# A change to a kernel

A Trainium2 kernel in Tile. Each change is traced through the code before it is run; then its result is given, and at the end why.

## The inputs

From the reference program:

~~~python
D_MODEL = 2048
BATCH = 1
SEQ = 1024
DEPTH = 1
HEAD_DIM = 128
N_Q_HEADS = 8
N_KV_HEADS = 2
GQA_GROUP = N_Q_HEADS // N_KV_HEADS
ATTN_WIDTH = N_Q_HEADS * HEAD_DIM
KV_WIDTH = N_KV_HEADS * HEAD_DIM
WINDOW = 128
BLOCK = 128
SPAN = BLOCK + 2 * WINDOW
N_BUCKETS = 32
MAX_DISTANCE = 128
POOL_SIZES = (2, 4, 8, 16)
N_POOL_GROUPS = len(POOL_SIZES)
POOL_WIDTH = D_MODEL // 2
POOL_GROUP_WIDTH = POOL_WIDTH // N_POOL_GROUPS
SPLIT_WIDTHS = (ATTN_WIDTH, KV_WIDTH, KV_WIDTH, ATTN_WIDTH, POOL_WIDTH, POOL_WIDTH)
SPLIT_POINTS = tuple(int(s) for s in np.cumsum(SPLIT_WIDTHS)[:-1])
IN_WIDTH = int(sum(SPLIT_WIDTHS))
N_BRANCHES = 2
EPS = 1e-6
NEG_INF = -1e30
kernel_name = "hybrid_swa_pool_gated_encoder"
_drawn_inputs = setup_inputs
def setup_inputs(seed: int = 0) -> dict:
    key = jax.random.key(seed)
    ks = jax.random.split(key, 18)
    D = D_MODEL
    nrm = lambda k, shape, s: jax.random.normal(k, shape, jnp.float32) * s
    return {
        "x": nrm(ks[0], (BATCH, SEQ, D), 1.0),
        "c": nrm(ks[1], (BATCH, D), 1.0),
        "rel_bias_table": nrm(ks[2], (N_BUCKETS, N_Q_HEADS), 0.5),
        "w_ada": nrm(ks[3], (DEPTH, D, 3 * D), 0.1 * D ** -0.5),
        "b_ada": nrm(ks[4], (DEPTH, 3 * D), 0.02),
        "pre_norm_g": 1.0 + nrm(ks[5], (DEPTH, D), 0.05),
        "post_norm_g": 1.0 + nrm(ks[6], (DEPTH, D), 0.05),
        "w_in": nrm(ks[7], (DEPTH, D, IN_WIDTH), D ** -0.5),
        "attn_sink": nrm(ks[8], (DEPTH, N_Q_HEADS), 0.5),
        "w_pool_group": nrm(ks[9], (DEPTH, N_POOL_GROUPS, POOL_GROUP_WIDTH, POOL_GROUP_WIDTH),
                            POOL_GROUP_WIDTH ** -0.5),
        "pool_scale": 1.0 + nrm(ks[10], (DEPTH, POOL_WIDTH), 0.1),
        "w_branch_attn": nrm(ks[11], (DEPTH, ATTN_WIDTH, D), ATTN_WIDTH ** -0.5),
        "w_branch_pool": nrm(ks[12], (DEPTH, POOL_WIDTH, D), POOL_WIDTH ** -0.5),
        "w_merge": nrm(ks[13], (DEPTH, D, N_BRANCHES * D), D ** -0.5),
        "b_merge": nrm(ks[14], (DEPTH, N_BRANCHES * D), 0.02),
        "w_out": nrm(ks[15], (DEPTH, D, D), D ** -0.5),
    }
def setup_inputs(seed=0):
    import zlib
    import numpy as np
    out = dict(_drawn_inputs(seed))
    spreads = {}
    factors = {'rel_bias_table': 8.0,
     'b_ada': 2.788,
     'pre_norm_g': 8.0,
     'post_norm_g': 8.0,
     'attn_sink': 8.0,
     'pool_scale': 8.0,
     'w_branch_attn': 5.722,
     'b_merge': 37.48}
    for name, (base, spread) in spreads.items():
        noise = np.random.default_rng([zlib.crc32(name.encode()), seed]).standard_normal(out[name].shape)
        drawn = base * np.exp(spread * noise) if base else spread * noise
        out[name] = __import__('jax').numpy.asarray(drawn.astype(out[name].dtype))
    for name, factor in factors.items():
        out[name] = (out[name] * factor).astype(out[name].dtype)
    return out
~~~

## The kernel

This version passes the check below. Parts that the changes do not touch are left out, as marked.

~~~python
import math
from collections import deque
from contextlib import ExitStack
import numpy as np
import concourse.bass as bass
import concourse.tile as tile
from concourse import mybir
from concourse.masks import make_identity
from concourse._compat import with_exitstack
F32 = mybir.dt.float32
F32R = mybir.dt.float32r
AF = mybir.ActivationFunctionType
# ... lines 13 to 15 left out
DRAM = bass.MemoryType.DRAM
P = 128
S = 1024
D = 2048
KT = D // P
# ... lines 21 to 25 left out
NB = S // P
# ... lines 27 to 29 left out
COL_Q, COL_K, COL_V, COL_GA, COL_U, COL_GP = 0, 1024, 1280, 1536, 2560, 3584
HALF = KT // 2
SEEDED = ("z0", "z1")
MOVING = ("B11", "T3", "T2", "B21", "T4", "T1", "B22")
@with_exitstack
def encoder_layer(ctx: ExitStack, tc: tile.TileContext, x, c, table, w_ada, b_ada, pre_g,
# ... lines 36 to 40 left out
    w_ada, w_in, w_pg, w_ba, w_bp, w_merge, w_out = (
        w[0] for w in (w_ada, w_in, w_pg, w_ba, w_bp, w_merge, w_out))
    def pool(name, bufs=1, **kw):
        return tc.tile_pool(name=name, bufs=bufs, reuse_waits="tile", **kw)
    const = ctx.enter_context(pool("const"))
    big = ctx.enter_context(pool("big", 56))
    wp = ctx.enter_context(pool("wpool"))
    dram = ctx.enter_context(tc.tile_pool(name="dram", bufs=1, space=DRAM))
    psum = ctx.enter_context(tc.tile_pool(name="psum", bufs=4, space=PSUM))
    cnt, pairs_, last_mm, last_lo = [0], [0], [None], [None]
    def uid(s):
        cnt[0] += 1
        return f"{s}_{cnt[0]}"
    def bank(tag, name="b"):
        return psum.tile([P, 512], F32, tag=tag, name=uid(name), bufs=1 if tag in SEEDED else 2)
    def slot(name, dt=F32R, shape=(P, 512)):
        return big.tile(list(shape), dt, tag="big", name=uid(name))
# ... lines 58 to 62 left out
    def placed(f):
        with ExitStack() as order:
            for ins in (last_mm[0], last_lo[0]):
                order.enter_context(tc.issue_after(ins.ins))
            f()
    def add(o, a, b, eng=None):
        (eng or nc.vector).tensor_tensor(o, a, b, ALU.add)
    def sub(o, a, b, eng=None):
        (eng or nc.vector).tensor_tensor(o, a, b, ALU.subtract)
    load = nc.sync.dma_start
    store = nc.sync.dma_start
    side_load = side_store = nc.gpsimd.dma_start
    ident = const.tile([P, P], F32, name="ident")
    make_identity(nc, ident)
    ones = const.tile([P, 1], F32, name="ones")
    nc.vector.memset(ones, 1.0)
    eps_t = const.tile([P, 1], F32, name="eps_t")
    nc.vector.memset(eps_t, EPS)
    sink_t = const.tile([P, NH], F32, name="sink_t")
    cols = const.tile([P, 104], F32, name="cols")
    sc = const.tile([P, KT], F32, name="sc")
    modc = const.tile([P, 2, KT], F32, name="modc")
    rstd = const.tile([P, NB], F32, name="rstd")
    NIN = 4608
    KS = 4
    RAMP = 6
    bias_d = dram.tile([NH, P * LINE], F32, name="bias_d")
    line_d = dram.tile([NH, LINE], F32, name="line_d")
    part_d = dram.tile([NIN + 2 * D, S], F32, name="part_d")
    ramp_d = [dram.tile([256, S], F32, name=f"ramp_d{i}") for i in range(RAMP)]
    proj_d = dram.tile([NIN + 2 * D, S], F32, name="proj_d")
    ya_d = dram.tile([NH * P, S], F32, name="ya_d")
    yp_d = dram.tile([NH * P, S], F32, name="yp_d")
    mp_d = dram.tile([D, S], F32, name="mp_d")
    po_d = dram.tile([S, D], F32, name="po_d")
    m_d = dram.tile([D, S], F32, name="m_d")
# ... lines 99 to 105 stand in the diff
        op[name][j] = (hi, lo)
    def new_op(n=4):
        return {m: [None] * n for m in MOVING}
    def pre_op(j, h1, h2, tmp):
        sub(h1[j][1], h1[j][1], h1[j][0])
        t2 = tmp()
        sub(t2, h2[j][1], h1[j][1])
        return t2
    def fill_op(op, js, h1, h2, t2):
        for j in js:
            put(op, "B11", j, h1[j][0])
            sub(h1[j][0], t2[j], h1[j][0])
        for j in js:
            put(op, "T3", j, h1[j][0])
        for j in js:
            put(op, "T2", j, t2[j])
        for j in js:
            put(op, "B21", j, h2[j][0])
            sub(h2[j][0], h2[j][0], t2[j])
        for name, src in (("T4", lambda j: h2[j][0]), ("T1", lambda j: h1[j][1]),
                          ("B22", lambda j: h2[j][1])):
            for j in js:
# ... lines 128 to 130 left out
    def load_raws(w, n0, row0, js):
        nj = len(js)
        r0 = row0 + ktile(0, js[0]) * P
        rows = w[r0:r0 + 2 * nj * P, n0:n0 + 256].rearrange("(j k p) n -> k p j n", k=2, p=P)
        if nj == 2:
            r = wp.tile([P, 2, 2, 256], F32, tag="raw", name=uid("raw"), bufs=4)
            halves = [r[:, 0], r[:, 1]]
        else:
            halves = [wp.tile([P, 4, 256], F32, tag="raw", name=uid("raw"), bufs=4) for _ in range(2)]
        for kh in range(2):
            load(halves[kh], rows[kh])
        return [[h[:, :, nt * P:(nt + 1) * P] for h in halves] for nt in range(2)]
    def load_parts(ev, part):
        parts = {}
        for blk in ("22", "21", "11", "12"):
            parts[blk] = ev.tile([P, 512], F32, tag="ev", name=uid("part"))
            load(parts[blk], part(blk))
# ... lines 148 to 154 stand in the diff
            hi = wp.tile([P, nj, P], F32R, tag="whi", name=uid("whi"), bufs=4)
            lo = wp.tile([P, nj, P], F32R, tag="wlo", name=uid("wlo"), bufs=4)
            last_lo[0] = split(hi, lo, src)
            return hi, lo
        def product(wts, mov, ps, fresh=False):
            hi, lo = wts
            for n, (w_, m_) in enumerate(((hi, 0), (hi, 1), (lo, 0))):
                for i, j in enumerate(js):
                    last_mm[0] = nc.tensor.matmul(ps, w_[:, i], op[mov][j][m_],
                                                  start=fresh and i == 0 and n == 0,
                                                  stop=i == nj - 1 and n == 2, skip_group_check=True)
        def new(name):
            return evs[0].tile([P, 512], F32, tag="ev", name=uid(name))
        def read(name, blk, ps):
            t = new(name)
            if part is None or name == "u2":
                nc.scalar.activation(t, ps, AF.Copy)
                ps = t
            if part is not None:
                add(t, ps, parts[blk])
            return t
        def result(blk, ps):
            if part is None:
                finish(blk, ps, None, new("c"))
            else:
                finish(blk, ps, parts[blk], parts[blk])
        pairs_[0] += 1
        bx, bz, bv = bank("mm", "X"), bank(SEEDED[pairs_[0] % 2], "Z"), bank("mm", "V")
        product(prep(a11), "B11", bx, True)
        nc.scalar.activation(bz, bx, AF.Copy)
        yield
        s3 = wp.tile([P, nj, P], F32, tag="ws", name=uid("ws"))
        sub(s3, a11, a21)
        product(prep(s3), "T3", bv, True)
# ... lines 189 to 192 left out
        product(prep(a11), "T2", bz)
        u2 = read("u2", "21", bz)
        yield
        product(prep(a12), "B21", bx)
        result("11", bx)
        sub(a12, a12, a11)
        yield
        def t4():
            product(prep(a22), "T4", bv)
            finish("21", bv, u2, u2)
        def t1():
            product(prep(a21), "T1", bz)
            u4 = new("u4")
            nc.scalar.activation(u4, bz, AF.Copy)
            add(p7, p7, u4)
# ... lines 208 to 211 left out
        product(prep(a12), "B22", bz)
        result("12", bz)
        yield
    def block(d, n0):
        def at(blk):
            r0 = n0 + (P if blk[0] == "2" else 0)
            s0 = 512 if blk[1] == "2" else 0
            return d[r0:r0 + P, s0:s0 + 512]
        return at
    def to_dram(dst):
        def finish(blk, ps, addend, res):
            if ps is not None and addend is None:
                nc.scalar.activation(res, ps, AF.Copy)
            elif ps is not None:
# ... lines 226 to 236 stand in the diff
            else:
# ... lines 238 to 243 stand in the diff
                placed(side.popleft())
        late.append(gen)
    def weight_of(n0):
        return (w_in, n0) if n0 < NIN else (w_merge, n0 - NIN)
    mid = ExitStack()
    xa2 = mid.enter_context(pool("xa2"))
    ramp = ExitStack()
    rp = ramp.enter_context(pool("ramp"))
    ev_ctx = ExitStack()
    evs[0] = ev = ev_ctx.enter_context(pool("ev1", 9, side="right"))
    early = ExitStack()
    ep = early.enter_context(pool("early", side="right"))
    rows = ev.tile([P, 512], F32, tag="ev", name="rows")[0:104, 0:P]
    for r0, src in ((0, c[0]), (16, b_ada[0, 0:D]), (32, b_ada[0, D:2 * D]),
# ... lines 258 to 261 left out
    nsink_t = const.tile([P, NH], F32, name="nsink_t")
    nc.vector.tensor_scalar(nsink_t, sink_t, -1.0, None, op0=ALU.mult)
    pr = bank("at")
    nc.tensor.transpose(pr[:, 0:104], rows, ident[0:104, 0:104])
    nc.vector.tensor_copy(cols, pr[:, 0:104])
    nc.scalar.activation(sc, cols[:, 0:16], AF.Silu)
    scz = xa2.tile([P, KT, 32], F32, name="scz")
    nc.vector.memset(scz, 0.0)
    nc.vector.tensor_copy(scz[:, :, 0], sc)
    XT = [rp.tile([P, HALF, 512], F32, name=f"XT{s}") for s in range(2)]
    xts = {}
    def fetch_rows_of_x(s):
        for si in range(4 * s, 4 * s + 4):
            for q in range(4):
                xts[si, q] = slot("xt", F32)
                load(xts[si, q], x[si * P:(si + 1) * P, q * 512:(q + 1) * 512])
    junk = [bank("at", "junk") for _ in range(2)]
    def norm_rows(si):
        ssq = ep.tile([P, 8], F32, tag="ssq", name=f"ssq{si}", bufs=4)
        for q in range(4):
            xt = xts[si, q]
# ... lines 283 to 290 left out
        for q in range(2):
            xt = xts[si, q]
# ... lines 293 to 296 left out
            pt = bank(("mm", SEEDED[si % 2])[q], "XT1")
# ... lines 298 to 321 left out
    def ada_slots(m, queue):
        tiles = []
        for kc in range(KT):
            tiles.append(slot("ada", F32, (P, 2, 256)))
            queue(tiles[kc], w_ada[kc * P:(kc + 1) * P, 0:2 * D].rearrange("p (g n) -> p g n", g=2)
                  [:, :, m * 256:(m + 1) * 256])
        return tiles
    def modulation(m, tiles):
        pv = []
# ... lines 331 to 346 left out
    def modulation_steps(m):
        st_ = {}
        def step(kc):
# ... lines 350 to 355 left out
            at = xa.tile([P, 2, 512], F32, tag="xa", name=uid("ada"))
# ... lines 357 to 371 left out
    ORDER = ([COL_K, COL_V] + [b + i * 256 for i in range(4) for b in (COL_Q, COL_GA)]
# ... lines 373 to 380 left out
    def fill_steps(j):
# ... lines 382 to 384 left out
        def begin():
# ... lines 386 to 389 left out
            put(op, "B11", j, b11)
        def sums():
            t2.append(rp.tile([P, 512], F32, tag="tf", name=uid("tf"), bufs=2))
            sub(b12, b12, b11)
            sub(t2[0], b22, b12)
            sub(b11, t2[0], b11)
        def fourth():
            put(op, "B21", j, b21)
            sub(b21, b21, t2[0])
        return [begin, sums, lambda: put(op, "T3", j, b11), lambda: put(op, "T2", j, t2[0]), fourth,
                lambda: put(op, "T4", j, b21), lambda: put(op, "T1", j, b12), lambda: put(op, "B22", j, b22)]
    def all_of(steps):
        for s_ in steps:
            s_()
    fetch_rows_of_x(0)
    fetch_rows_of_x(1)
    ada = [ada_slots(0, load)]
    raws = [load_raws(*weight_of(ORDER[0]), 0, (0, 1))]
    for si in range(NB):
        norm_rows(si)
    early.close()
    claim((0,))
# ... lines 412 to 431 stand in the diff
        ahead = jj * RAMP + i + 3
# ... lines 433 to 439 stand in the diff
                  if i == RAMP - 1 else None)
    assert not side
    ramp.close()
    pev = ramp.enter_context(pool("rampev", 6))
    for i in range(RAMP):
        ramp_pair(1, i, parts[i], (3, lambda i=i: parts.update({i + 1: load_parts(pev, block(ramp_d[i + 1], 0))}))
                  if i < RAMP - 1 else None)
    flush()
    ramp.close()
    xa = mid.enter_context(pool("xa", 5))
    i = RAMP
    def pass1(n, side, every=(0, 2, 4, 6), then=None):
        nonlocal i
        for m in range(n):
            w, n0 = weight_of(ORDER[i])
            run(strassen(w, n0, 0, range(4), op, to_dram(block(part_d, ORDER[i]))),
                side, every, None, then if m == n - 1 else None)
            i += 1
    gate_ctx = ExitStack()
    gp = gate_ctx.enter_context(pool("gatep"))
    gacc = gp.tile([P, D], F32, name="gacc")
    def gate_step(kc, q):
        qs = slice(q * 1024, (q + 1) * 1024)
        at = xa.tile([P, 1024], F32, tag="xa", name=uid("gada"))
        side_load(at, w_ada[kc * P:(kc + 1) * P, 2 * D + q * 1024:2 * D + (q + 1) * 1024])
        if kc == 0:
            nc.vector.tensor_scalar(gacc[:, qs], at, sc[:, 0:1], None, op0=ALU.mult)
        else:
            nc.vector.scalar_tensor_tensor(gacc[:, qs], at, sc[:, kc:kc + 1], gacc[:, qs],
                                           op0=ALU.mult, op1=ALU.add)
    tab = gp.tile([33, NH], F32, name="tab")
    def bias_lines():
        nc.gpsimd.memset(tab, 1.0)
        side_load(tab[0:32, :], table)
        oh = ev.tile([P, 512], F32, tag="ev", name="oh")[0:33, :]
        side_load(oh, onehot)
        pb = bank("sc")
        nc.tensor.matmul(pb[0:NH, :], tab, oh, start=True, stop=True)
        bl = ev.tile([P, 512], F32, tag="ev", name="bl")[0:NH, :]
        nc.scalar.activation(bl, pb[0:NH, :], AF.Copy)
# ... lines 480 to 501 stand in the diff
        t = [[tile_() for _ in range(2)] for _ in range(2)]
        for k in range(2):
            for h_ in range(2):
                side_load(t[k][h_], w_out[r0 + k * P:r0 + (k + 1) * P, h_ * 1024 + n0:h_ * 1024 + n0 + 512])
        def sums():
            (a11, a21), (a12, a22) = t
            sub(a21, a11, a21)
            sub(a22, a22, a21)
            add(a11, a11, a22)
            sub(a12, a12, a22)
            for n, s_ in enumerate((a11, a21, a12, a22)):
                side_store(ws_d[q][j * P:(j + 1) * P, n * 512:(n + 1) * 512], s_)
        return sums
    def with_sums(steps, first, stride, ns, tile_):
        got = {}
        def begin(f, n):
            got[n] = weight_sums(n, tile_)
            f()
        def end(f, n):
            f()
            got.pop(n)()
        for i_, n in enumerate(ns):
            a, b = first + i_ * stride, first + i_ * stride + 3
            steps[a] = lambda f=steps[a], n=n: begin(f, n)
            steps[b] = lambda f=steps[b], n=n: end(f, n)
        return steps
    steps = [s_ for m in (2, 3) for s_ in modulation_steps(m)]
    steps += [lambda kc=kc, q=q: gate_step(kc, q) for q in range(2) for kc in range(KT)]
    def in_ring():
        if not halves:
            t = xa.tile([P, 2, 512], F32, tag="xa", name=uid("wsum"))
            halves.extend([t[:, 0], t[:, 1]])
# ... lines 534 to 541 stand in the diff
    mid.close()
    ev_ctx.close()
    ev_ctx = ExitStack()
    evs[0] = ev = ev_ctx.enter_context(pool("ev1b", 6, side="right"))
    mid = ExitStack()
    sp = mid.enter_context(pool("src"))
# ... lines 548 to 554 stand in the diff
        side_load(xt, x[si * P:(si + 1) * P, c0:c0 + 512])
        nc.scalar.activation(xt, xt, AF.Copy, scale=rstd[:, si:si + 1])
        return xt
    def turn_x(si, q, xt):
        pt = bank("sc")
        for j in range(4):
            nc.tensor.transpose(pt[:, j * P:(j + 1) * P], xt[:, j * P:(j + 1) * P], ident)
        nc.scalar.activation(H[si // 4][:, 4 * q:4 * q + 4, (si % 4) * P:(si % 4 + 1) * P],
                             pt.rearrange("p (k t) -> p k t", k=4), AF.Copy)
    held = {}
# ... lines 565 to 575 stand in the diff
        t2[j] = pre_op(j, h1, h2, x_tile)
    side.extend(lambda j=j: pre(j) for j in range(4))
    def put_all(o, name, h1, h2, t2):
        for j in range(4):
            src = {"B11": h1[j][0], "T3": h1[j][0], "T2": t2[j], "B21": h2[j][0], "T4": h2[j][0],
                   "T1": h1[j][1], "B22": h2[j][1]}[name]
            put(o, name, j, src)
            if name == "B11":
                sub(h1[j][0], t2[j], h1[j][0])
            elif name == "B21":
                sub(h2[j][0], h2[j][0], t2[j])
    def refill(*h):
        o = new_op()
        part_of = lambda *names: [lambda n=n: put_all(o, n, *h) for n in names]
        return o, {4: part_of("B11")}, part_of("T3", "T2"), {0: part_of("B21"), 1: part_of("T4"),
                                                             3: part_of("T1"), 5: part_of("B22")}
    op2, ahead, before, among = refill(h1, h2, t2)
    pass1(PAIRS - i, side, (0, 1, 3, 4, 6), ahead)
# ... lines 594 to 597 left out
    side = deque()
    def next_pair(every=(0, 1, 3, 4, 6), then=None):
        n = ORDER[pidx[0]]
        w, n0 = weight_of(n)
        run(strassen(w, n0, HALF * P, range(4), op, to_dram(block(proj_d, n)),
                     block(part_d, n)), side, every, None, then)
        pidx[0] += 1
    next_pair(then=among)
    mid.close()
    for _ in range(3):
        next_pair()
    with pool("attn") as ap:
        kv = {}
        def take_kv(kvh, what, halves=(0, 1)):
            if 0 in halves:
                kv[what] = tuple(ap.tile([P, S], F32R, tag=what + n, name=uid(what)) for n in ("hi", "lo"))
            hi, lo = kv[what]
            col = (COL_K if what == "k" else COL_V) + kvh * P
            for s in halves:
                sl = slice(s * 512, (s + 1) * 512)
# ... lines 618 to 625 left out
        qraw, q, bt, g, pr, pv = {}, {}, {}, {}, {}, {}
        LAG_T, LAG_V = 1, 2
        UNITS = [(hp, j) for hp in range(NH // 2) for j in range(NB)]
# ... lines 629 to 637 left out
        def split_q(e):
            hi = ap.tile([P, 512], F32R, tag=f"qhi{e}", name=uid("qhi"))
# ... lines 640 to 653 left out
        def scores(u, e):
# ... lines 655 to 666 left out
            nc.vector.tensor_tensor_reduce(out=p, in0=sps, in1=bt[e][:, off:off + n * P],
                                           scale=-1.0, scalar=nsink_t[:, h:h + 1], op0=ALU.add,
# ... lines 669 to 675 left out
        def turn(u, e):
            _, n = blk(UNITS[u][1])
            if e == 0:
                pv[u] = [ap.tile([P, 3, 2, P], F32R, tag=f"pp{i}", name=uid("pp")) for i in range(2)]
            p = pr.pop((u, e))
            pt = bank("at", "PT")
# ... lines 682 to 684 left out
        def values(u):
# ... lines 686 to 688 left out
            po = bank("at", "PV")[:, 0:2 * P]
# ... lines 690 to 729 left out
    with pool("pool") as pp:
        pooled, sil = {}, {}
        def window(g, w, j):
# ... lines 733 to 752 left out
            hi = pp.tile([P, S], F32R, tag="phi", name=f"phi{i}", bufs=2)
# ... lines 754 to 757 left out
        def mix(g, j):
# ... lines 759 to 771 left out
            for s in range(2):
                sl = slice(s * 512, (s + 1) * 512)
                ps = bank("at")
                for k in range(2):
                    hi, lo = pooled[2 * g + k]
# ... lines 777 to 790 left out
    sp = ysrc.enter_context(pool("ysrc"))
    def y_steps(yd, store_to):
        def get(k, s):
            t = sp.tile([P, 512], F32, tag="y", name=uid("y"), bufs=16)
            load(t, yd[k * P:(k + 1) * P, s * 512:(s + 1) * 512])
            h1, h2, _ = store_to
# ... lines 797 to 811 left out
    evs[0] = ev = ev_ctx.enter_context(pool("ev3", 6, side="right"))
    for b, w in enumerate((w_ba, w_bp)):
# ... lines 814 to 832 left out
        def fetch_gate(i, blk, b=b):
            gt = ev.tile([P, 512], F32, tag="gt", name=uid("gt"), bufs=4)
# ... lines 835 to 839 left out
        for _ in range(4):
            fetch_gate(*wanted.popleft())
        for i in range(8):
            def finish(blk, ps, addend, res, gates=gates, i=i, b=b):
                gt = gates.pop((i, blk))
                if ps is not None and addend is None:
                    nc.vector.tensor_tensor(res, ps, gt, ALU.mult)
                else:
                    if ps is not None:
                        add(res, ps, addend)
                    nc.vector.tensor_tensor(res, res, gt, ALU.mult)
                if b == 0:
                    store(block(mp_d, i * 256)(blk), res)
                else:
# ... lines 854 to 856 left out
                    else:
                        dst = ev.tile([P, 512], F32, tag="pv", name=uid("pv"), bufs=2)
                    load(dst, block(mp_d, i * 256)(blk))
                    add(dst, dst, res)
                    if i >= KS:
                        store(block(m_d, i * 256)(blk), dst)
                    elif blk == "12":
                        merged_sums(i)
                if wanted:
                    fetch_gate(*wanted.popleft())
            if b == 1 and i == 7:
                side.extend([lambda: None] * 3)
                side.extend(lambda j=j: put(op_m, "B11", j, m_t[2 * j, 0]) for j in range(KS))
            run(strassen(w, i * 256, 0, range(4), op, finish), side,
                (0, 2, 4) if b == 0 else range(7))
        flush()
        assert not side
    def mslot(name, dt=F32, shape=(P, 512)):
        return mr.tile(list(shape), dt, tag="mraw", name=uid(name))
# ... lines 876 to 885 stand in the diff
            return
        q, name = queue.popleft()
        tiles = []
        for g in range(0, KS, 2):
            r = wp.tile([P, 2, 512], F32, tag="raw", name=uid("wr"), bufs=4)
            if name[0] == "a":
                r0, n0 = (q // 2 * 8 + 2 * g) * P, (int(name[1]) - 1) * 1024 + q % 2 * 512
                load(r, w_out[r0:r0 + 4 * P, n0:n0 + 512]
                     .rearrange("(j k p) n -> k p j n", k=2, p=P)[int(name[2]) - 1])
            else:
                c0 = SUMS.index(name) * 512
                load(r, ws_d[q][g * P:(g + 2) * P, c0:c0 + 512].rearrange("(j p) n -> p j n", p=P))
            tiles += [r[:, 0], r[:, 1]]
        loaded.append(tiles)
    def prep_wo():
        if not loaded:
# ... lines 902 to 908 stand in the diff
                lo = wp.tile([P, 512], F32R, tag="wlo", name=uid("wlo"), bufs=4)
            split(hi, lo, src)
            ws.append((hi, lo))
        ready.append(ws)
    def product(mov, banks, fresh, by_rows=False):
        ws = ready.popleft()
        load_wo()
        order = [(t, j) for t in range(4) for j in range(KS)] if by_rows else \
            [(t, j) for j in range(KS) for t in range(4)]
        for t, j in order:
            hi, lo = op[mov][j]
            wh, wl = ws[j]
            ts_ = slice(t * P, (t + 1) * P)
            for n, (m_, w_) in enumerate(((hi, wh), (hi, wl), (lo, wh))):
                nc.tensor.matmul(banks[t], m_[:, ts_], w_, start=fresh and j == 0 and n == 0,
                                 stop=j == KS - 1 and n == 2, skip_group_check=True)
        prep_wo()
    def four(tag, bufs=4):
        return [ev.tile([P, 512], F32, tag=tag, name=uid(tag), bufs=bufs) for _ in range(4)]
# ... lines 928 to 951 stand in the diff
        product("B21", bx, False)
# ... lines 953 to 959 stand in the diff
        product("T1", bx, True)
        summed("22", u3, bx)
        fetch_op(4)
        product("T4", bz, False)
        copied("21", bz)
        fetch_op(5)
        product("B22", bx, False)
        summed("12", u2, bx)
        fetch_op(6)
    def put_first(n):
        if n == 0:
            for j in range(KS):
                put(op, "B21", j, m_t[2 * j + 1, 0])
                sub(m_t[2 * j + 1, 0], m_t[2 * j + 1, 0], mt2[j])
        elif n < 5:
            name, k, s = (("T3", 0, 0), ("T1", 0, 1), ("T4", 1, 0), ("B22", 1, 1))[n - 1]
            for j in range(KS):
                put(op, name, j, m_t[2 * j + k, s])
    def later_sums(j):
        b = [[mslot("lm") for _ in range(2)] for _ in range(2)]
        t2 = mslot("lt")
        for k in range(2):
            for s in range(2):
                r0 = (8 + 2 * j + k) * P
                load(b[k][s], m_d[r0:r0 + P, s * 512:(s + 1) * 512])
        sub(b[0][1], b[0][1], b[0][0])
        sub(t2, b[1][1], b[0][1])
        sub(b[0][0], t2, b[0][0])
        sub(b[1][0], b[1][0], t2)
        for name, t in (("T1", b[0][1]), ("T2", t2), ("T3", b[0][0]), ("T4", b[1][0])):
            store(mt_d[name][j * P:(j + 1) * P, :], t)
    later_op = new_op(KS)
    def put_later(n):
        if n < 2:
# ... lines 994 to 1000 stand in the diff
                r0, s = (8 + 2 * j + int(name[1]) - 1) * P, int(name[2]) - 1
                load(t, m_d[r0:r0 + P, s * 512:(s + 1) * 512])
            put(later_op, name, j, t)
    def first_fetch(n):
        put_first(n)
        if n >= 5:
            later_sums(n - 5)
    def new_banks(q):
        sets = [[bank(g, "OUT") for g in SETS[(q + k) % 2]] for k in range(2)]
        return sets
    load_wo()
    load_wo()
    prep_wo()
# ... lines 1014 to 1135 stand in the diff
        'b_merge', 'w_out']
def _bucket_rows():
    rel = np.arange(LINE) - 255
    n = np.abs(rel)
    nf = np.maximum(n, 1).astype(np.float32)
    large = 8 + (np.log(nf / np.float32(8)) / np.float32(math.log(16.0)) * np.float32(8)).astype(np.int32)
    large = np.minimum(large, 15)
    bucket = np.where(rel > 0, 16, 0) + np.where(n < 8, n, large)
    rows = np.zeros((33, LINE), np.float32)
    ok = n <= 128
    rows[bucket[ok], np.arange(LINE)[ok]] = 1.0
    rows[32, ~ok] = NEG
    return rows
def kernel(**inputs):
# ... lines 1150 to 1154 left out
    for name, a in given:
        arrays[f"in_{name}_dram"] = a
        args.append(nc.dram_tensor(f"in_{name}_dram", a.shape, mybir.dt.from_np(a.dtype),
                                   kind="ExternalInput").ap())
    args.append(nc.dram_tensor("out_0_dram", (1, S, D), F32, kind="ExternalOutput").ap())
# ... lines 1160 to 1163 left out
~~~

## The check

Each version is built for the chip and then run in the instruction-level simulator with its race detector on. The run must end, and the outputs must be finite and agree with the reference within bounds. A version can fail by a data race, a semaphore race, a deadlock, NaN or inf, wrong values, a read of memory that it has not written, or a refusal by the build. The simulator fills memory that was never written with NaN and refuses most reads of bytes that still belong to an earlier tile. Tile gives a tile its slot at its first write; tiles of one tag take their slots in the order in which the code first writes them, while other ready work may be reordered; a deadlock over slots is found when the kernel is built.

## Change 1, to the kernel above

~~~diff
--- before.py
+++ after.py
@@ -99,7 +99,6 @@
     pg_d = dram.tile([1, D], F32, name="pg_d")
     ws_d = [dram.tile([KS * P, 4 * 512], F32, name=f"ws_d{q}") for q in range(4)]
     mt_d = {n: dram.tile([KS * P, 512], F32, name=f"mt_{n}") for n in ("T1", "T2", "T3", "T4")}
-    o_d = dram.tile([S, D // 2], F32, name="o_d")
     def put(op, name, j, src):
         hi, lo = op[name][j] or (slot(f"{name}h"), slot(f"{name}l"))
         split(hi, lo, src)
@@ -148,7 +147,7 @@
         return parts
     def strassen(w, n0, row0, js, op, finish, part=None, raws=None, swap=False):
         nj = len(js)
-        raws = raws or load_raws(w, n0, row0, js)
+        raws = raws or fetched.popleft()
         (a11, a12), (a21, a22) = raws
         parts = load_parts(evs[0], part) if callable(part) else part
         def prep(src):
@@ -226,11 +225,14 @@
                 add(res, ps, addend)
             store(dst(blk), res)
         return finish
-    late, evs = [], [None]
+    late, evs, fetched, wanted_w = [], [None], deque(), deque()
+    def fetch_weights():
+        if wanted_w:
+            fetched.append(load_raws(*wanted_w.popleft(), range(4)))
     def flush():
         if late:
             next(late.pop())
-    def run(gen, side=None, every=(0, 2, 4, 6), at=None, then=None):
+    def run(gen, side=None, every=(0, 2, 4, 6), at=None, then=None, ahead=True):
         for i in range(7):
             if i == 2:
                 flush()
@@ -238,6 +240,8 @@
                 next(gen)
             for f in (then or {}).get(i, ()):
                 f()
+            if i == 3 and ahead:
+                fetch_weights()
             if at and i == at[0]:
                 at[1]()
             if side and i in every:
@@ -412,20 +416,24 @@
     ada.append(ada_slots(1, load))
     claim((1,))
     raws += [load_raws(*weight_of(ORDER[i]), 0, (0, 1)) for i in (1, 2)]
-    ada += [ada_slots(m, side_load) for m in (2, 3)]
+    mark = const.tile([P, 1], F32, name="mark")
+    come = ada[1][KT - 3][:, 0, 0:1]
+    with tc.issue_after(nc.gpsimd.tensor_tensor(mark, come, come, ALU.add).ins):
+        ada += [ada_slots(m, side_load) for m in (2, 3)]
     for m in range(2):
         all_of(modulation(m, ada[m]))
+        if m == 1:
+            for tag in SEEDED * 5:
+                hi = op["B11"][0][0]
+                nc.tensor.matmul(bank(tag, "OPEN"), hi[:, 0:P], hi, start=True, stop=True)
         all_of(fill_steps(m))
     claim((2, 3))
     side = deque([lambda: None] * (7 * RAMP))
-    for m, g0, f0 in ((2, 4, 12), (3, 15, 27)):
+    for m, g0, f0 in ((2, 10, 14), (3, 20, 25)):
         for n, f in enumerate(modulation(m, ada[m])):
-            side[g0 + 2 * n] = f
+            side[g0 + n] = f
         for n, f in enumerate(fill_steps(m)):
             side[f0 + 2 * n] = f
-    for tag in SEEDED:
-        hi = op["B11"][0][0]
-        nc.tensor.matmul(bank(tag, "OPEN"), hi[:, 0:P], hi, start=True, stop=True)
     def ramp_pair(jj, i, parts, at):
         w, n0 = weight_of(ORDER[i])
         dst = block(part_d, ORDER[i]) if jj else block(ramp_d[i], 0)
@@ -433,7 +441,10 @@
         if ahead < 2 * RAMP:
             raws.append(load_raws(*weight_of(ORDER[ahead % RAMP]), 0, ((0, 1), (2, 3))[ahead // RAMP]))
         run(strassen(w, n0, 0, (2 * jj, 2 * jj + 1), op, to_dram(dst), parts, raws[jj * RAMP + i]),
-            side, range(7), at)
+            side, range(7), at, ahead=jj * RAMP + i == 2 * RAMP - 1)
+    wanted_w.extend((*weight_of(n0), 0) for n0 in ORDER[RAMP:])
+    wanted_w.extend((*weight_of(n0), HALF * P) for n0 in ORDER)
+    wanted_w.extend((w, n * 256, 0) for w in (w_ba, w_bp) for n in range(8))
     parts = {}
     for i in range(RAMP):
         ramp_pair(0, i, None, (4, lambda: parts.update({0: load_parts(ev, block(ramp_d[0], 0))}))
@@ -480,22 +491,22 @@
         side_store(line_d, bl)
         side_store(bias_d.rearrange("h (p l) -> h p l", l=LINE),
               bass.AP(line_d.tensor, line_d.offset, [[LINE, NH], [0, P], [1, LINE]]))
-    gsum = {}
-    def gate_row(n):
-        if n < 8:
-            gsum[n] = bank("at")
-            nc.tensor.matmul(gsum[n][0:1, 0:256], ones, gacc[:, n * 256:(n + 1) * 256],
-                             start=True, stop=True)
-        n -= 1
-        if n < 0:
-            return
-        sl = slice(n * 256, (n + 1) * 256)
-        grow = gp.tile([1, 3, 256], F32, tag="grow", name=uid("grow"))
-        side_load(grow[:, 0, :], b_ada[0:1, 2 * D + n * 256:2 * D + (n + 1) * 256])
-        side_load(grow[:, 1, :], post_g[0:1, sl])
-        add(grow[:, 2, :], gsum.pop(n)[0:1, 0:256], grow[:, 0, :])
-        nc.vector.tensor_tensor(grow[:, 2, :], grow[:, 2, :], grow[:, 1, :], ALU.mult)
-        side_store(pg_d[:, sl], grow[:, 2, :])
+    grow = gp.tile([KT, 4, P], F32, name="grow")
+    gcol = gp.tile([P, KT], F32, name="gcol")
+    def gate_columns():
+        pg = bank("at")
+        for k in range(KT):
+            nc.tensor.matmul(pg[:, k:k + 1], gacc[:, k * P:(k + 1) * P], ones, start=True, stop=True)
+        nc.vector.tensor_copy(gcol, pg[:, 0:KT])
+    def gate_row():
+        pt = bank("at")
+        nc.tensor.transpose(pt[0:KT, 0:P], gcol, ident)
+        add(grow[:, 2], pt[0:KT, 0:P], grow[:, 0])
+        nc.vector.tensor_tensor(grow[:, 3], grow[:, 2], grow[:, 1], ALU.mult)
+        side_store(pg_d.rearrange("a (r p) -> (a r) p", p=P), grow[:, 3])
+    def fetch_gate_row():
+        side_load(grow[:, 0], b_ada[0, 2 * D:3 * D].rearrange("(r p) -> r p", p=P))
+        side_load(grow[:, 1], post_g[0].rearrange("(r p) -> r p", p=P))
     def weight_sums(n, tile_):
         q, j = n // 4, n % 4
         r0, n0 = (q // 2 * 8 + 2 * j) * P, q % 2 * 512
@@ -534,8 +545,8 @@
         return halves.popleft()
     halves = deque()
     side = deque(with_sums(steps, 14, 6, range(8), in_ring))
-    side.extend(lambda n=n: gate_row(n) for n in range(9))
-    side.insert(100, bias_lines)
+    side.extend((gate_columns, gate_row))
+    side.insert(9, lambda: (fetch_gate_row(), bias_lines()))
     pass1(-(-len(side) // 4), side)
     assert not side
     gate_ctx.close()
@@ -548,7 +559,9 @@
     H = [sp.tile([P, HALF, 512], F32, name=f"H{s}") for s in range(2)]
     h = {HALF + k: [H[s][:, k] for s in range(2)] for k in range(HALF)}
     def x_tile():
-        return sp.tile([P, 512], F32, tag="xt2", name=uid("xt"), bufs=8)
+        return sp.tile([P, 512], F32, tag="xt2", name=uid("xt"), bufs=4)
+    def sum_tile():
+        return sp.tile([P, 512], F32, tag="ws2", name=uid("wsum"), bufs=4)
     def fetch_x(si, q):
         xt = x_tile()
         c0 = 1024 + q * 512
@@ -565,11 +578,11 @@
     def x_step(n):
         if n < 2 * NB:
             held[n] = fetch_x(n // 2, n % 2)
-        if n >= 2:
-            turn_x((n - 2) // 2, n % 2, held.pop(n - 2))
-    steps = [lambda n=n: x_step(n) for n in range(2 * NB + 2)]
+        if n >= 3:
+            turn_x((n - 3) // 2, (n - 3) % 2, held.pop(n - 3))
+    steps = [lambda n=n: x_step(n) for n in range(2 * NB + 3)]
     steps += [lambda k=k, s=s: modulate((nc.scalar, nc.vector)[s], h[k][s], k) for k in h for s in range(2)]
-    side = deque(with_sums(steps, 2, 4, range(8, 16), x_tile))
+    side = deque(with_sums(steps, 2, 4, range(8, 16), sum_tile))
     h1, h2 = ({j: h[HALF + ktile(kh, j)] for j in range(4)} for kh in range(2))
     t2 = {}
     def pre(j):
@@ -876,10 +889,11 @@
     op = op_m
     PRODUCTS = (("B11", "a11"), ("T2", "s2"), ("B21", "a12"), ("T3", "s3"), ("T1", "s1"), ("T4", "a22"),
                 ("B22", "s4"))
+    BLOCKS = (0, 1, 3, 2)
     ORDERS = [PRODUCTS] * 3 + [PRODUCTS[:4] + (PRODUCTS[5], PRODUCTS[4], PRODUCTS[6])]
     SUMS = ("s1", "s3", "s4", "s2")
     SETS = (("sc", "sc", "at", "at"), ("mm", "mm", *SEEDED))
-    queue = deque((q, w) for q in range(4) for _, w in ORDERS[q])
+    queue = deque((q, w) for n, q in enumerate(BLOCKS) for _, w in ORDERS[n])
     loaded, ready = deque(), deque()
     def load_wo():
         if not queue:
@@ -902,7 +916,7 @@
             return
         ws = []
         for src in loaded.popleft():
-            if not queue and not loaded:
+            if len(queue) + len(loaded) == 1:
                 hi, lo = slot("whi"), slot("wlo")
             else:
                 hi = wp.tile([P, 512], F32R, tag="whi", name=uid("whi"), bufs=4)
@@ -928,24 +942,30 @@
     def at_rows(d, blk, t, i):
         r0, n0 = (int(blk[1]) - 1) * 512 + t * P, (int(blk[0]) - 1) * (d.shape[1] // 2) + i * 512
         return d[r0:r0 + P, n0:n0 + 512]
-    def out_sums(q, banks, fetch_op):
-        i = q % 2
+    def out_sums(i, banks, fetch_op, keep=None):
         bx, bz = banks
+        def tiles(tag):
+            return four(tag) if keep is None else [mslot("po") for _ in range(4)]
+        def done(name, t, r):
+            if keep is None:
+                store(at_rows(po_d, name, t, i), r)
+            else:
+                keep.setdefault(name, []).append(r)
         def copied(name, ps):
             for t in range(4):
-                r = ev.tile([P, 512], F32, tag="pv", name=uid("c"), bufs=2)
+                r = ev.tile([P, 512], F32, tag="pv", name=uid("c"), bufs=2) if keep is None else mslot("po")
                 nc.scalar.activation(r, ps[t], AF.Copy)
-                store(at_rows(po_d, name, t, i), r)
+                done(name, t, r)
         def summed(name, r, ps):
             for t in range(4):
                 add(r[t], ps[t], r[t])
-                store(at_rows(po_d, name, t, i), r[t])
+                done(name, t, r[t])
         product("B11", bx, True)
         for t in range(4):
             nc.scalar.activation(bz[t], bx[t], AF.Copy)
         fetch_op(0)
         product("T2", bz, False)
-        u2 = four("ev")
+        u2 = tiles("ev")
         for t in range(4):
             nc.scalar.activation(u2[t], bz[t], AF.Copy)
         fetch_op(1)
@@ -953,7 +973,7 @@
         copied("11", bx)
         fetch_op(2)
         product("T3", bz, False)
-        u3 = four("gt")
+        u3 = tiles("gt")
         for t in range(4):
             nc.scalar.activation(u3[t], bz[t], AF.Copy)
         fetch_op(3)
@@ -994,7 +1014,7 @@
             later_sums(2 + n)
         name = PRODUCTS[n][0]
         for j in range(KS):
-            t = mslot("lm")
+            t = ev.tile([P, 512], F32, tag=("gt", "ev")[n % 2], name=uid("lm"), bufs=4)
             if name[0] == "T":
                 load(t, mt_d[name][j * P:(j + 1) * P, :])
             else:
@@ -1014,122 +1034,107 @@
     for j in range(KS):
         put(op, "T2", j, mt2[j])
         sub(m_t[2 * j, 0], mt2[j], m_t[2 * j, 0])
+    kept, last = {}, {}
     out_sums(0, new_banks(0), first_fetch)
-    out_sums(1, new_banks(1), put_later)
+    out_sums(1, new_banks(1), put_later, kept)
     op = later_op
     pgrow = []
     for n in range(2):
         pgrow.append(mr.tile([P, D // 2], F32, tag="raw2", name=uid("pgrow"), bufs=2))
         load(pgrow[n], pg_d[0:1, n * D // 2:(n + 1) * D // 2].to_broadcast([P, D // 2]))
     ssq = const.tile([P, NB, 4], F32, name="ssq")
-    parts, rows_x, rows_o = {}, {}, {}
-    def fetch_sums(i, blk):
-        parts[blk] = [mslot("po") for _ in range(4)]
+    rows_x = {}
+    def fetch_sums(blk, tile_):
+        last[blk] = [tile_() for _ in range(4)]
         for t in range(4):
-            load(parts[blk][t], at_rows(po_d, blk, t, i))
+            side_load(last[blk][t], at_rows(po_d, blk, t, 0))
     def squares(i, blk, t, r):
         junk = ev.tile([P, 512], F32, tag="pv", name=uid("jk"), bufs=2)
         si, sl_ = (int(blk[1]) - 1) * 4 + t, 2 * i + int(blk[0]) - 1
         nc.scalar.activation(junk, r, AF.Square, accum_out=ssq[:, si, sl_:sl_ + 1])
-    def weigh(i, blk, r):
-        nc.vector.tensor_tensor(r, r, pgrow[int(blk[0]) - 1][:, i * 512:(i + 1) * 512], ALU.mult)
+    def weigh(i, blk, r, ps):
+        nc.vector.tensor_tensor(r, ps, pgrow[int(blk[0]) - 1][:, i * 512:(i + 1) * 512], ALU.mult)
     def take(i, blk, ps, r):
         for t in range(4):
             add(r[t], ps[t], r[t])
             squares(i, blk, t, r[t])
-            weigh(i, blk, r[t])
-            if i == 0:
-                store(at_rows(o_d, blk, t, 0), r[t])
+            weigh(i, blk, r[t], r[t])
     def seeded(ps, r):
         for t in range(4):
             add(r[t], ps[t], r[t])
+    def opening(banks, r12, then):
+        bx, bz = banks
+        product("B11", bx, True)
+        for t in range(4):
+            nc.scalar.activation(bz[t], bx[t], AF.Copy)
+        then()
+        product("T2", bz, False)
+        seeded(bz, r12)
+        product("B21", bx, False)
+    def ev_tile(tag):
+        return ev.tile([P, 512], F32, tag=tag, name=uid("po"), bufs=4)
     bx, bz = new_banks(2)
-    fetch_sums(0, "12")
-    product("B11", bx, True)
-    for t in range(4):
-        nc.scalar.activation(bz[t], bx[t], AF.Copy)
-    fetch_sums(0, "11")
-    product("T2", bz, False)
-    seeded(bz, parts["12"])
-    fetch_sums(0, "22")
-    product("B21", bx, False)
-    take(0, "11", bx, parts["11"])
+    opening((bx, bz), kept["12"], lambda: None)
+    take(1, "11", bx, kept["11"])
     product("T3", bz, False)
-    seeded(bz, parts["22"])
-    fetch_sums(0, "21")
+    seeded(bz, kept["22"])
+    fetch_sums("12", lambda: ev_tile("ev"))
+    fetch_sums("11", lambda: ev_tile("gt"))
     product("T1", bx, True)
-    take(0, "22", bx, parts["22"])
+    take(1, "22", bx, kept["22"])
     product("T4", bz, False)
-    take(0, "21", bz, parts["21"])
+    take(1, "21", bz, kept["21"])
     product("B22", bx, False)
-    take(0, "12", bx, parts["12"])
-    def by_dma(half, t, n):
-        return n in (0, 2) if half == 0 else n == 0 and t == 0
+    take(1, "12", bx, kept["12"])
     def fetch_rows(half, t):
         si = half * 4 + t
-        rows_x[si] = [None if by_dma(half, t, n) else slot("xr", F32) for n in range(4)]
-        rows_o[si] = [slot("orow", F32) for _ in range(2)]
-        for n in range(2):
-            load(rows_o[si][n], o_d[si * P:(si + 1) * P, n * 512:(n + 1) * 512])
+        rows_x[si] = [slot("xr", F32) for _ in range(4)]
         for n in range(4):
-            if rows_x[si][n] is not None:
-                load(rows_x[si][n], x[si * P:(si + 1) * P, n * 512:(n + 1) * 512])
+            side_load(rows_x[si][n], x[si * P:(si + 1) * P, n * 512:(n + 1) * 512])
     def finish_rows(half, t):
         si = half * 4 + t
         s_ = const.tile([P, 4], F32, tag="st", name=uid("st"), bufs=2)
         nc.vector.tensor_reduce(s_[:, 0:1], ssq[:, si], op=ALU.add, axis=AX.X)
         nc.scalar.activation(s_[:, 1:2], s_[:, 0:1], AF.Sqrt, bias=eps_t, scale=1.0 / D)
         nc.vector.reciprocal(s_[:, 2:3], s_[:, 1:2])
-        o_ = {0: rows_o[si][0], 2: rows_o[si][1], 1: parts[f"1{half + 1}"][t], 3: parts[f"2{half + 1}"][t]}
-        for n in (0, 2, 3, 1):
-            at = slice(si * P, (si + 1) * P), slice(n * 512, (n + 1) * 512)
-            if by_dma(half, t, n):
-                nc.scalar.activation(o_[n], o_[n], AF.Copy, scale=s_[:, 2:3])
-                nc.gpsimd.dma_start(o_[n], x[at], accum_op=ALU.add)
-            else:
-                nc.vector.scalar_tensor_tensor(o_[n], o_[n], s_[:, 2:3], rows_x[si][n],
-                                               op0=ALU.mult, op1=ALU.add)
-            store(out[at], o_[n])
+        for n in (1, 3, 2, 0):
+            o_ = (last, kept)[n % 2][f"{n // 2 + 1}{half + 1}"][t]
+            nc.vector.scalar_tensor_tensor(o_, o_, s_[:, 2:3], rows_x[si][n], op0=ALU.mult, op1=ALU.add)
+            store(out[si * P:(si + 1) * P, n * 512:(n + 1) * 512], o_)
     bx, bz = new_banks(3)
-    fetch_sums(1, "12")
-    product("B11", bx, True)
-    for t in range(4):
-        nc.scalar.activation(bz[t], bx[t], AF.Copy)
-    fetch_sums(1, "11")
-    product("T2", bz, False)
-    seeded(bz, parts["12"])
-    fetch_sums(1, "22")
-    fetch_sums(1, "21")
-    product("B21", bx, False)
-    take(1, "11", bx, parts["11"])
+    def fetch_second():
+        for blk in ("22", "21"):
+            fetch_sums(blk, lambda: slot("po", F32))
+    opening((bx, bz), last["12"], fetch_second)
+    take(0, "11", bx, last["11"])
     for t in range(2):
         fetch_rows(0, t)
     product("T3", bz, False)
     for t in range(4):
-        add(bx[t], bz[t], parts["21"][t])
+        add(bx[t], bz[t], last["21"][t])
     for t in range(4):
-        add(bz[t], bz[t], parts["22"][t])
-        sub(parts["12"][t], parts["12"][t], bz[t])
+        add(bz[t], bz[t], last["22"][t])
+        sub(last["12"][t], last["12"][t], bz[t])
     for t in range(2, 4):
         fetch_rows(0, t)
-    def summed_rows(half, ps, r):
-        for t in range(4):
-            squares(1, f"2{half + 1}", t, ps[t])
-            nc.vector.tensor_tensor(r[t], ps[t], pgrow[1][:, 512:1024], ALU.mult)
-    product("T4", bx, False)
-    summed_rows(0, bx, parts["21"])
+    product("T4", bx, False, by_rows=True)
+    for t in range(2):
+        fetch_rows(1, t)
     for t in range(4):
+        squares(0, "21", t, bx[t])
+        weigh(0, "21", last["21"][t], bx[t])
+        finish_rows(0, t)
+    product("T1", bz, False, by_rows=True)
+    for t in range(2, 4):
         fetch_rows(1, t)
-    product("T1", bz, False)
-    summed_rows(1, bz, parts["22"])
     for t in range(4):
-        finish_rows(0, t)
+        squares(0, "22", t, bz[t])
+        weigh(0, "22", last["22"][t], bz[t])
+        add(bz[t], bz[t], last["12"][t])
     product("B22", bz, False, by_rows=True)
     for t in range(4):
-        r = parts["12"][t]
-        add(r, bz[t], r)
-        squares(1, "12", t, r)
-        weigh(1, "12", r)
+        squares(0, "12", t, bz[t])
+        weigh(0, "12", last["12"][t], bz[t])
         finish_rows(1, t)
 _INS = ['x', 'c', 'rel_bias_table', 'w_ada', 'b_ada', 'pre_norm_g', 'post_norm_g', 'w_in',
         'attn_sink', 'w_pool_group', 'pool_scale', 'w_branch_attn', 'w_branch_pool', 'w_merge',
~~~

### Trace

1. Hunks in order.
   - `o_d` is removed.
   - `strassen` takes raws from `fetched`, which `fetch_weights` fills at `i == 3` of `run` (tag `raw`, 4 bufs).
   - A Pool `mark` op reads `ada[1][13]` and orders the side loads of `ada[2]` and `ada[3]`.
   - The OPEN matmuls (banks z0, z1) move and become ten.
   - The indices of `side` for modulation and fill change.
   - `ramp_pair` passes `ahead`, and `wanted_w` is filled.
   - `gate_row` becomes `gate_columns`, `gate_row` and `fetch_gate_row`, with `grow` [16,4,128] and `gcol` [128,16].
   - `xt2` goes to 4 bufs, `ws2` is new, and the x lag becomes 3.
   - The output blocks run 0, 1, 3, 2. Block 1 is kept in `mraw`, later operands load into `gt`/`ev`, and the weights for the last-but-one product go into `big`.
   - The tail is rewritten around `kept` and `last`.

2. Weight queue: does every pop find the right entry? Ramp pairs pass `raws` explicitly. At k = 11 `ahead` is true, so `i == 3` fetches `ORDER[6]`. The first `pass1` generator pops it and its own step 3 fetches `ORDER[7]`. The list then runs over `ORDER` at row `HALF * P` and over eight column blocks of each branch weight, the order in which the printed `next_pair` and branch loops consume it. At the last branch pair `if wanted_w:` is false, so nothing remains.

3. Slots of `raw`: a full fetch takes two tiles. The previous pair's last product is traced by `flush()` at `i == 2`, before the fetch at 3. Current 2 plus next 2 is 4, equal to the bufs.

4. `mark`: `come` is an SBUF fp32 [128,1] view written by a sync load, which is legal on Pool. The new edge makes `ada[2]` wait for a load traced earlier. That load needs slots given up by x rows, and nothing in it needs `ada[2]`, so this edge closes no cycle.

5. OPEN: `hi = op["B11"][0][0]` is read at m = 1. `fill_steps(0)` ran in trip m = 0, and its `begin` does `put(op, "B11", j, b11)`. The operand is written. Each matmul covers 512 columns and 128 partitions with `start=True`, so all the bits of the bank end up set.

6. The side table. `side = deque([lambda: None] * (7 * RAMP))` has 42 entries. The loop now reads `((2, 10, 14), (3, 20, 25))`, with `side[g0 + n] = f` for modulation and `side[f0 + 2 * n] = f` for fill. `fill_steps` returns eight callables: begin, sums, T3, T2, fourth, T4, T1, B22.
   - Trip m = 2: modulation starts at 10. Fill goes to 14 (begin), 16 (sums), 18 (T3), 20 (T2), 22 (fourth), 24 (T4), 26 (T1), 28 (B22).
   - Trip m = 3: modulation n = 0 goes to 20, n = 1 to 21, n = 2 to 22, n = 3 to 23. Fill goes to 25, 27, ..., 39.

   Do the two sets meet? Index 20 is assigned twice. The second assignment replaces `lambda: put(op, "T2", j, t2[0])` for j = 2.

7. How long is the list from `modulation`? Its body is left out. It cannot be empty if it is to compute the modulation that `all_of(modulation(m, ada[m]))` runs, so n = 0 alone hits index 20. With three or more entries index 22 is also replaced, and `fourth` for j = 2 is lost: both `put(op, "B21", j, b21)` and `sub(b21, b21, t2[0])`. In the old version m = 2 fill held the even indices 12 to 26, and m = 3 modulation held odd ones from 15. The parities differed and nothing met.

8. Is the lost T2 put made elsewhere? `all_of(fill_steps(m))` covers m = 0 and 1 only. The side queue runs each entry once through `placed(side.popleft())`. After 42 pops `assert not side` holds, so no check catches it. `op2` is another operand set. No printed line writes T2 of j = 2.

9. Who reads it? `ramp_pair(1, i, ...)` passes `(2 * jj, 2 * jj + 1)`, which is (2, 3). `strassen` issues `product(prep(a11), "T2", bz)`, whose loop reads `op[mov][j][m_]` with mov T2, j 2 and m_ 0 and 1. `claim((2, 3))` runs just before the side table. Its body is left out, but its name and place suggest that it sets those pairs of `big` tiles, which `put` then takes through `op[name][j] or ...`. Such tiles would have no `put` for their contents: a matmul operand never filled. If the entry were still None, subscripting it would stop the build instead.

10. Gate: `pg[:, k:k + 1]` is gacc block transposed times ones, sixteen disjoint columns of one bank. `gcol` is copied whole, and the transpose gives [16,128]. `add` has one PSUM input. `fetch_gate_row` enters at index 9, before `gate_row` at the end, so `grow[:, 0]` and `grow[:, 1]` have writers.

11. x tiles: at n the held tiles are n-3 to n, four of four. `turn_x` then frees one. Weight sums use four `ws2` tiles from a to a+3, and the next set starts at a+4. `pre` needs four `xt2` tiles once x is done.

12. Output weights: in product p the prep leaves 26 - p sets, so the test equals 1 at p = 25, where T1's weights are prepared. Slots of `big` in block 2: 8 freed by B11 go to `po`. T2, B21 and T3 free 24 more, against 16 for x rows and 8 for those weights. 32 against 32 fits, and T4 frees 8 before the next rows.

13. Kept results: block 1 puts u2, u3 and the two copied blocks in 16 `mraw` tiles (the buf count is left out). `later_sums(2)` and `(3)` release theirs after stores. Index check in `finish_rows`: n = 2(b-1)+i picks `last` for i = 0 and `kept` for i = 1, matching `at_rows`.

14. The seed `add(bz[t], bz[t], last["12"][t])` before B22: the Trainium skill's PSUM page says Vector writes leave the written-bits alone. Earlier matmuls set them, so B22 accumulates onto the seed. The preceding subtraction of `bz` cancels the 22 part, so the algebra holds.

15. Weighing: the tail and the queue trace clean on the printed lines. The collision at index 20 is certain on every schedule and is met in the seventh ramp pair, well before any output. The T2 operand of j = 2 is read with no `put` having filled it. The forecast is a read of unwritten memory; a build refusal is the lesser possibility, depending on the unseen body of `claim`.

Verdict before the run: it reads memory that it has not written, or goes out of bounds (chance of passing: 4 in 100).

### Result

The version read memory that it had not written, or went out of bounds.

~~~text
RuntimeError: Attempt to read data for sbuf tensor T2h_171_762 (id: 163) accessed memory that's potentially conflicting with
  - ada_123_528 (line 57, id: 131)
~~~

## Trying a fix

Steps 6 to 9 found it: index 20 drops T2's put for j = 2. The read tensor T2h_171_762 (id 163) is likely that claimed tile; its bytes still belong to ada_123_528 (id 131), made on line 57, the `slot` line. Index 22 likely lost the fourth step too.

~~~diff
--- before.py
+++ after.py
@@ -430,7 +430,7 @@
     claim((2, 3))
     side = deque([lambda: None] * (7 * RAMP))
-    for m, g0, f0 in ((2, 10, 14), (3, 20, 25)):
+    for m, g0, gap, f0 in ((2, 10, 1, 14), (3, 17, 2, 25)):
         for n, f in enumerate(modulation(m, ada[m])):
-            side[g0 + n] = f
+            side[g0 + gap * n] = f
         for n, f in enumerate(fill_steps(m)):
             side[f0 + 2 * n] = f
~~~

The old table passed with 4 + 2n ahead of fill at 12, so `modulation` has at most four entries. They now stand at 10 to 13 and at 17, 19, 21, 23, clear of fills 14 to 28 and 25 to 39. Modulation 3 starts three steps earlier but ends no later, a small slot risk. The larger risk is a second fault in the rewritten tail, whose buffer counts are partly unprinted; a pass is still likelier. Chance of passing: 82 in 100.

The patched version passed the check.

The run confirms that the operand is written before it is read; it was not made on a chip. The patch cures the fault: every `put` keeps its own index. It gives up consecutive steps for the second `modulation`, which start at 17, not 20. Starting at 19 with fill from 27 would also keep the indices apart. The limit of four entries is inferred from the passing table, and the tile's tie to `claim` is a guess at left-out lines. The rewritten tail passed as a whole; no hunk was tested alone.

## Why change 1 failed

The rule is in the code: a deque slot holds one callable, and an operand needs its `put` before a product reads it. Before the change parity protected the entries: one fill held the even indices 12 to 26, while the modulation and fill after it held odd ones from 15. A chip would multiply leftover bytes as T2, so its results would be wrong too (not run).

The trace in hindsight. Step 6 decided it, by listing both index sets and finding 20 in each; steps 8 and 9 carried it to the unwritten T2 operand. The modulation indices 21 to 23 in step 6 and the length in step 7 rest on the left-out body of `modulation`, though n = 0 alone suffices for index 20. Step 9 guessed at `claim`; the first result settles its doubt, since the T2 tile existed and was read, so the entry was not None. No message showed a loss of `fourth` at 22 separately; the odd indices of the patched version rule it out too. The clean findings on the weight queue, x tiles and tail fit the passing run.

To carry over. When callables are placed into a schedule list by computed index, write out every index set with its stride and check that no two meet; a replaced entry leaves the list length unchanged, so an `assert not side` will not notice the lost write.
